# A change to a kernel

A Trainium2 kernel in raw Bass. Each change is traced through the code before it is run; then its result is given, and at the end why.

## The inputs

From the reference program:

~~~python
D_MODEL = 1024
BATCH = 1
SEQ = 1024
DEPTH = 1
MLA_HEADS = 8
QK_NOPE = 64
QK_ROPE = 32
V_HEAD = 64
Q_LORA = 256
KV_LORA = 128
ROPE_THETA = 10000.0
Q_BLOCK = 128
MLA_WIDTH = MLA_HEADS * V_HEAD
RWKV_HEADS = 8
RWKV_HEAD = 64
RWKV_WIDTH = RWKV_HEADS * RWKV_HEAD
DECAY_LORA = 64
A_LORA = 64
GATE_LORA = 128
GN_EPS = 64e-5
N_BRANCHES = 2
MIX_WIDTH = MLA_WIDTH + RWKV_WIDTH
FFN_HIDDEN = 2816
CONV_WIDTH = 3
NORM_EPS = 1e-6
MLA_COLS = Q_LORA + KV_LORA + QK_ROPE
RWKV_COLS = 3 * RWKV_WIDTH + A_LORA + 2 * DECAY_LORA + 2 * GATE_LORA
GATE_COLS = N_BRANCHES * D_MODEL
IN_COLS = MLA_COLS + RWKV_COLS + GATE_COLS
GLA_HEADS = 4
GLA_DK = 64
GLA_DV = 128
GLA_QK_WIDTH = GLA_HEADS * GLA_DK
GLA_WIDTH = GLA_HEADS * GLA_DV
GATE_RANK = 16
GATE_NORMALIZER = 16.0
CHUNK = 64
CONV_WIDTH_2 = D_MODEL // 2
CONV_GROUPS = 8
CONV_K = 3
MIX_WIDTH_2 = GLA_WIDTH + CONV_WIDTH_2
D_FF = int(math.ceil(8 * D_MODEL / 3 / 256) * 256)
COL_Q = GLA_QK_WIDTH
COL_K = GLA_QK_WIDTH
def setup_inputs(seed=0):
    out = dict(first_inputs(seed))
    for name, value in second_inputs(seed + 1).items():
        if name != "x":
            out[name + "_2"] = value
    return out
def setup_inputs(seed=0):
    import zlib
    import numpy as np
    out = dict(_drawn_inputs(seed))
    spreads = {}
    factors = {'q_a_norm_g': 8.0,
     'kv_a_norm_g': 8.0,
     'qn_norm_g': 8.0,
     'qr_norm_g': 8.0,
     'kn_norm_g': 8.0,
     'kr_norm_g': 8.0,
     'w2': 57.617,
     'ln_x_b': 14.53,
     'ffn_conv_b': 4.086,
     'b_gate_2': 8.0,
     'gla_norm_g_2': 24.45,
     'norm2_g_2': 5.06,
     'norm_f_g_2': 8.028,
     'a0': 6.959,
     'k_k': 5.621,
     'k_a': 5.123,
     'ln_x_g': 5.934,
     'norm_ffn_g': 2.739}
    for name, (base, spread) in spreads.items():
        noise = np.random.default_rng([zlib.crc32(name.encode()), seed]).standard_normal(out[name].shape)
        drawn = base * np.exp(spread * noise) if base else spread * noise
        out[name] = __import__('jax').numpy.asarray(drawn.astype(out[name].dtype))
    for name, factor in factors.items():
        out[name] = (out[name] * factor).astype(out[name].dtype)
    return out
~~~

## The kernel

This version passes the check below. Parts that the changes do not touch are left out, as marked.

~~~python
from contextlib import ExitStack
import math
import numpy as np
import concourse.bass as bass
from concourse import mybir
F32 = mybir.dt.float32
I32 = mybir.dt.int32
ACT = mybir.ActivationFunctionType
ALU = mybir.AluOpType
AX = mybir.AxisListType
P = 128
S = 1024
D = 1024
NT = S // P
FF = 2816
NF = FF // P
EPS = 1e-6
GN_EPS = 64e-5
EH = math.exp(-0.5)
SCALE = 1.0 / math.sqrt(96.0)
CONST = ["ident", "SU", "IU", "SL", "IL", "DU", "DL", "OU", "OL", "BD", "TCF", "TCB", "TRI", "REST"]
COLS = [("col", 2), ("invf", 16)]
PCOLS = [("g_mix", 8), ("g_qa", 2), ("g_kva", 1), ("mup", 16), ("mun", 16), ("bg", 16), ("g_ffn", 8),
# ... lines 24 to 45 left out
    def __init__(self, sem):
        self.sem, self.n, self.q, self.seen = sem, 0, [], {}
    def wait(self, *toks):
        for t in toks:
            if t is None:
                continue
            if isinstance(t, list):
                self.wait(*t)
            elif self.seen.get(id(t[0]), 0) < t[1]:
                self.seen[id(t[0])] = t[1]
                self.q.append(lambda e, t=t: e.wait_ge(t[0], t[1]))
    def do(self, fn, *toks):
        self.wait(*toks)
        self.n += 1
        self.q.append(lambda e: fn(e).then_inc(self.sem, 1))
        return (self.sem, self.n)
    def quiet(self, fn, *toks):
        self.wait(*toks)
        self.q.append(lambda e: fn(e))
    def run(self, e):
        for f in self.q:
            f(e)
class Slot:
    def __init__(self, sem, ap=None):
        self.sem, self.n, self.ap, self.free = sem, 0, ap, None
    def dma(self, eng, out, in_, *toks):
        eng.wait(*toks)
        self.n += 16
        eng.q.append(lambda e: e.dma_start(out, in_).then_inc(self.sem, 16))
        return (self.sem, self.n)
def interleave(*gens):
    gens = list(gens)
    while gens:
        for g in list(gens):
            try:
                next(g)
            except StopIteration:
                gens.remove(g)
class K:
    pass
def program(nc, a, out):
    ctx = ExitStack()
    with ctx:
        nsem = [0]
        def sem(name):
            return ctx.enter_context(nc.semaphore(name))
        def sb(name, n):
            return ctx.enter_context(nc.sbuf_tensor(name, [P, n], F32))
        PE, VE, AE, GE, SP = [Eng(sem(f"s_{n}")) for n in ("pe", "ve", "ae", "ge", "sp")]
        def slot(ap=None):
            nsem[0] += 1
            return Slot(sem(f"d{nsem[0]}"), ap)
        X = sb("X", 8192)
        W = sb("W", 4096)
        W1 = sb("W1", 2052)
        NCST = len(CONST) * P + 18
        CS = sb("CS", NCST)
        NPC = sum(n for _, n in PCOLS)
        PC = sb("PC", NPC)
        SM = sb("SM", 1024)
        OTB = sb("OTB", 512)
        def region(st, name, n, dt=F32):
            return st.enter_context(nc.sbuf_tensor(name, [P, n], dt))[:, :]
        FR = mybir.dt.float32r
        room = ExitStack()
        HT, AR, EX = [region(room, n, w) for n, w in (("HT", 8192), ("AR", 22528), ("EX", 4096))]
        ps = ctx.enter_context(nc.psum_tensor("ps", [P, 8, 512], F32))
# ... lines 113 to 120 left out
        def v3(ap, k):
            return ap.rearrange("p (a b) -> p a b", a=k)
        def bc(ap, k):
            return ap.unsqueeze(1).broadcast_to([P, k, ap.shape[1]])
        def bl(ap, k):
            return ap.unsqueeze(2).broadcast_to([P, ap.shape[1], k])
# ... lines 127 to 148 left out
        def release(b, tok, n=1):
            for i in range(n):
                bank_free[b + i] = tok
                bank_held[b + i] = False
        ring = [slot(W[:, i * 1024:(i + 1) * 1024]) for i in range(4)]
        ring_at = [0]
        def load_w(src, n=1024):
            r = ring[ring_at[0] % 4]
            ring_at[0] += 1
            t = r.dma(SP, r.ap[:, 0:n], src, r.free)
            r.free = None
            return r, t
        def mm(o, l, r, start, stop, *toks, mark=False, lax=False):
            f = lambda e: e.matmul(o, l, r, start=start, stop=stop, **({"skip_group_check": True} if lax else {}))
            if mark:
                return PE.do(f, *toks)
            PE.quiet(f, *toks)
        def tr(o, i, *toks, mark=False):
            f = lambda e: e.transpose(o, i, ident)
            if mark:
                return PE.do(f, *toks)
            PE.quiet(f, *toks)
        def act(o, i, f, *toks, **kw):
            return AE.do(lambda e: e.activation(o, i, f, **kw), *toks)
        def tt(o, x, y, op, *toks, eng=None):
            return (eng or VE).do(lambda e: e.tensor_tensor(o, x, y, op), *toks)
        def ts(o, x, s1, s2, o1, o2, *toks, eng=None):
            if s2 is None:
                return (eng or VE).do(lambda e: e.tensor_scalar(o, x, s1, None, o1), *toks)
            return (eng or VE).do(lambda e: e.tensor_scalar(o, x, s1, s2, o1, o2), *toks)
        def stt(o, x, s, y, o1, o2, *toks):
            return VE.do(lambda e: e.scalar_tensor_tensor(out=o, in0=x, scalar=s, in1=y, op0=o1, op1=o2), *toks)
        def red(o, x, *toks, op=ALU.add):
            return VE.do(lambda e: e.tensor_reduce(o, x, AX.X, op), *toks)
        def recip(o, x, *toks):
            return VE.do(lambda e: e.reciprocal(o, x), *toks)
        def cp(eng, o, x, *toks):
            if eng is AE:
                return act(o, x, ACT.Copy, *toks)
            return eng.do(lambda e: e.tensor_copy(o, x), *toks)
        def memset(eng, o, v, *toks):
            return eng.do(lambda e: e.memset(o, v), *toks)
        def last(eng):
            return (eng.sem, eng.n) if eng.n else None
        def all_done():
            return [last(e) for e in (PE, VE, AE, GE)]
        def sm(at, n):
            return SM[:, at:at + n]
        def rstd(o, n, eps, *toks):
            t = ts(o, o, 1.0 / n, eps, ALU.mult, ALU.add, *toks)
            t = act(o, o, ACT.Sqrt, t)
            return recip(o, o, t)
        def transposes(xs, k0, *toks):
            b, fr = acquire()
            for j in range(4):
                tp = tr(ps[:, b, j * P:(j + 1) * P], xs[:, (k0 + j) * P:(k0 + j + 1) * P], fr, *toks, mark=(j == 3))
            return b, tp
        def norm_rows(t, xs, *toks):
            xt = X[:, t * D:(t + 1) * D]
            ss = sm(t, 1)
            tq = act(xs, xt, ACT.Square, *toks, accum_out=ss)
            tq = rstd(ss, D, EPS, tq)
            return ts(xs, xt, ss, None, ALU.mult, None, tq)
# ... lines 212 to 226 left out
        def bg_step():
            if bg[0] is not None and next(bg[0], "end") == "end":
                bg[0] = None
        def need(tok_h, h):
            while isinstance(tok_h, dict) and h not in tok_h:
                assert bg[0] is not None
                bg_step()
            return tok_h[h]
        def start_norm(gain, free):
            ready, tok_h = {}, {}
            tmp = [W1[:, 0:1024], W1[:, 1024:2048]]
            nt = v3(OTB[:, :], 4)
            def run():
                fr = [free, free]
                nt_free = free
                while 0 not in ready:
                    yield
                cur = norm_rows(0, tmp[0], ready[0], free)
                yield
                for t in range(NT):
                    nxt = None
                    if t + 1 in ready:
                        nxt = norm_rows(t + 1, tmp[(t + 1) % 2], ready[t + 1], fr[(t + 1) % 2])
                    for h in range(2):
                        b, tp = transposes(tmp[t % 2], 4 * h, cur)
                        hi, lo = [v3(q, 8)[:, 4 * h:4 * h + 4, t * P:(t + 1) * P] for q in (HH, HL)]
                        te = tt(nt, v3(ps[:, b, :], 4), bl(gain[:, 4 * h:4 * h + 4], P), ALU.mult, tp, nt_free)
                        release(b, te)
                        th = act(hi, nt, ACT.Copy, te, free)
                        nt_free = tt(lo, nt, hi.bitcast(F32), ALU.subtract, th)
                        if t % 4 == 3 and h == 1:
                            tok_h[t // 4] = nt_free
                        if h == 0:
                            yield
                    fr[t % 2] = tp
                    yield
                    if nxt is None and t < NT - 1:
                        while t + 1 not in ready:
                            yield
                        nxt = norm_rows(t + 1, tmp[(t + 1) % 2], ready[t + 1], fr[(t + 1) % 2])
                        yield
                    cur = nxt
            bg[0] = run()
            return ready, tok_h
        HT3 = v3(HT[:, :], 8)
        def feat(src, ncol, tok_h, HT3):
            r, tw = load_w(src)
            w3 = v3(r.ap, 8)
            res = []
            for h in range(2):
                b, fr = acquire()
                for k in range(8):
                    tk = mm(ps[0:ncol, b, :], w3[:, k, 0:ncol], HT3[:, k, h * 512:(h + 1) * 512],
                            k == 0, k == 7, tw, tok_h[h], fr, mark=(k == 7))
                res.append((b, tk))
            r.free = tk
            return res
        xsl = [slot() for _ in range(NT)]
        t_x = [xsl[t].dma(SP, X[:, t * D:(t + 1) * D], a["x"][t * P:(t + 1) * P, :]) for t in range(NT)]
        A = 0
        MC = AR[:, 0:3328]
        CQT = AR[:, 3328:5376]
        CKT = AR[:, 5376:6400]
        WUQ = AR[:, 6400:7936]
        WUKV = AR[:, 7936:8960]
        Q = AR[:, 8960:15104]
        WM = AR[:, 15104:18432]
        tmpn = [AR[:, 18432:19456], AR[:, 19456:20480]]
        s_m = slot()
        t_wm = s_m.dma(SP, v3(WM, 8), a["w_mla"])
        t_wm = s_m.dma(SP, v3(WUQ, 2), a["w_uq"].rearrange("(k p) n -> p k n", p=P))
        t_wm = s_m.dma(SP, WUKV, a["w_ukv"])
        GB = AR[:, 20480:20480 + 192]
        t_wm = s_m.dma(SP, GB[:, 0:64], a["qn_norm_g"].partition_broadcast(P).rearrange("p a n -> p (a n)"))
        t_wm = s_m.dma(SP, GB[:, 64:96], a["qr_norm_g"].partition_broadcast(P).rearrange("p a n -> p (a n)"))
        t_wm = s_m.dma(SP, GB[:, 96:160], a["kn_norm_g"].partition_broadcast(P).rearrange("p a n -> p (a n)"))
        t_wm = s_m.dma(SP, GB[:, 160:192], a["kr_norm_g"].partition_broadcast(P).rearrange("p a n -> p (a n)"))
        POS = AR[:, 20672:20680].bitcast(I32)
        t_wm = s_m.dma(SP, POS, a["pos"])
        AE.wait(t_cst)
        VE.wait(t_cst)
        t_h = norm_first(pc["g_mix"], t_x, tmpn, HT)
        g_d = a["g_d"]
        gst = [slot(W1[:, 512 * i:512 * i + 512]) for i in range(4)]
        def gates_gen():
            i = 0
            for n in range(16):
                r, tw = load_w(a["w_g"][n])
                w3 = v3(r.ap, 8)
                for h in range(2):
                    b, fr = acquire()
                    for k in range(8):
                        tk = mm(ps[:, b, :], w3[:, k, :], HT3[:, k, h * 512:(h + 1) * 512], k == 0, k == 7, tw, t_h[h],
                                fr, mark=(k == 7))
                    r.free = tk
                    st_ = gst[i % 4]
                    te = act(st_.ap, ps[:, b, :], ACT.Sigmoid, tk, st_.free, bias=pc["bg"][:, n:n + 1])
                    release(b, te)
                    st_.free = st_.dma(GE, g_d[n, h], st_.ap, te, st_.free)
                    i += 1
                    yield
        gates = gates_gen()
        def run_gates(n):
            for _ in range(n):
                next(gates, None)
        MC3 = v3(MC, 8)
        WM3 = v3(WM, 8)
        for t in range(NT):
            b, fr = acquire()
            for k in range(8):
                tk = mm(ps[:, b, 0:416], HT3[:, k, t * P:(t + 1) * P], WM3[:, k, :], k == 0, k == 7, t_h[t // 4], t_wm, fr,
                        mark=(k == 7))
            te = cp(AE, MC3[:, t, :], ps[:, b, 0:416], tk)
            release(b, te)
        t_mc = te
        tk_m = tk
        run_gates(4)
        SQ = WM
        SQ3 = v3(SQ, 8)
        tq = tt(SQ, MC, MC, ALU.mult, t_mc, tk_m)
        ss = v3(sm(16, 24), 3)
        tq1 = red(ss[:, 0, :], SQ3[:, :, 0:256], tq)
        tq2 = red(ss[:, 1, :], SQ3[:, :, 256:384], tq)
        tq3 = red(ss[:, 2, :], SQ3[:, :, 384:416], tq)
        ts(ss[:, 0, :], ss[:, 0, :], 1.0 / 256, EPS, ALU.mult, ALU.add, tq1)
        ts(ss[:, 1, :], ss[:, 1, :], 1.0 / 128, EPS, ALU.mult, ALU.add, tq2)
        tq = ts(ss[:, 2, :], ss[:, 2, :], 1.0 / 32, EPS, ALU.mult, ALU.add, tq3)
        tq = act(sm(16, 24), sm(16, 24), ACT.Sqrt, tq)
        tq = recip(sm(16, 24), sm(16, 24), tq)
        tn = None
        for i, (lo, hi) in enumerate(((0, 256), (256, 384), (384, 416))):
            tn = tt(MC3[:, :, lo:hi], MC3[:, :, lo:hi], bl(ss[:, i, :], hi - lo), ALU.mult, tq)
        CQ3 = v3(CQT, 2)
        for t in range(NT):
            b, fr = acquire()
            for j in range(3):
                tk = tr(ps[:, b, j * P:(j + 1) * P], MC3[:, t, j * P:(j + 1) * P], tn, fr, mark=(j == 2))
            te = tt(CQ3[:, :, t * P:(t + 1) * P], v3(ps[:, b, 0:256], 2), bl(pc["g_qa"], P), ALU.mult, tk)
            te = ts(CKT[:, t * P:(t + 1) * P], ps[:, b, 256:384], pc["g_kva"], None, ALU.mult, None)
            release(b, te)
        t_cT = te
        POSF = sm(40, 8)
        ANG, COS, SIN, TMP = [AR[:, 20700 + 128 * i:20828 + 128 * i] for i in range(4)]
        tr0 = cp(VE, POSF, POS, t_wm)
        tr0 = tt(v3(ANG, 8), bl(POSF, 16), bc(cst["invf"], 8), ALU.mult, tr0)
        MAGIC = 12582912.0
        tr0 = ts(TMP, ANG, 1.0 / (2 * math.pi), MAGIC, ALU.mult, ALU.add, tr0)
        tr0 = ts(TMP, TMP, -MAGIC, None, ALU.add, None, tr0)
        C1 = 6.28125
        C2 = float(np.float32(int((2 * math.pi - C1) * 2 ** 20) / 2 ** 20))
        C3 = 2 * math.pi - C1 - C2
        for c in (C1, C2, C3):
            tr0 = stt(ANG, TMP, -c, ANG, ALU.mult, ALU.add, tr0)
        LIM = 3.1415925
        tr0 = ts(ANG, ANG, LIM, -LIM, ALU.min, ALU.max, tr0)
        tr1 = stt(TMP, ANG, -1.0, ANG, ALU.mult, ALU.max, tr0)
        tr1 = ts(TMP, TMP, -1.0, math.pi / 2, ALU.mult, ALU.add, tr1)
        act(SIN, ANG, ACT.Sin, tr0)
        t_rope = act(COS, TMP, ACT.Sin, tr1)
        Q4 = Q.rearrange("p (t h d) -> p t h d", t=8, h=8)
        Q3 = v3(Q, 8)
        KV3 = v3(X[:, :], 8)
        KV4 = X[:, :].rearrange("p (t h d) -> p t h d", t=8, h=8)
        WUQ3 = v3(WUQ, 2)
        for t in range(NT):
            for hh in range(2):
                b, fr = acquire()
                for k in range(2):
                    tk = mm(ps[:, b, 0:384], CQ3[:, k, t * P:(t + 1) * P], WUQ3[:, k, hh * 384:(hh + 1) * 384],
                            k == 0, k == 1, t_cT, fr, mark=(k == 1))
                te = cp(AE, Q3[:, t, hh * 384:(hh + 1) * 384], ps[:, b, 0:384], tk)
                release(b, te)
                b, fr = acquire()
                tk = mm(ps[:, b, :], CKT[:, t * P:(t + 1) * P], WUKV[:, hh * 512:(hh + 1) * 512], True, True, fr,
                        t_cT, mark=True)
                tv = cp(VE, KV3[:, t, hh * 512:(hh + 1) * 512], ps[:, b, :], tk, last(GE))
                release(b, tv)
        t_q, t_kv = te, tv
        s_v = slot()
        for h in range(8):
            t_vd = s_v.dma(GE, a["v_d"][h].rearrange("p (t n) -> p t n", t=8), KV4[:, :, h, 64:128], t_kv)
        run_gates(5)
        SQ = AR[:, 0:4096]
        SQn = SQ.rearrange("p (t h d) -> p t h d", t=8, h=8)
        ssq = [v3(sm(64 + 64 * i, 64), 8) for i in range(3)]
        KR = AR[:, 21300:21556]
        KR3 = v3(KR, 8)
        tkr = tt(KR3, MC3[:, :, 384:416], bc(GB[:, 160:192], 8), ALU.mult, tn, t_wm)
        PE_t = last(PE)
        g3 = lambda ap, o: ap.rearrange("p t h d -> p (t h) d")
        tq = tt(g3(SQn, 0), g3(Q4[:, :, :, 0:64], 0), g3(Q4[:, :, :, 0:64], 0), ALU.mult, t_q, t_kv, tkr, PE_t)
        tq = red(sm(64, 64), g3(SQn, 0), tq)
        SQr = SQ[:, 0:2048].rearrange("p (g d) -> p g d", d=32)
        tq = tt(SQr, g3(Q4[:, :, :, 64:96], 0), g3(Q4[:, :, :, 64:96], 0), ALU.mult, tq)
        tq = red(sm(128, 64), SQr, tq)
        tq = tt(g3(SQn, 0), g3(KV4[:, :, :, 0:64], 0), g3(KV4[:, :, :, 0:64], 0), ALU.mult, tq)
        tq = red(sm(192, 64), g3(SQn, 0), tq)
        ts(sm(64, 64), sm(64, 64), 1.0 / 64, EPS, ALU.mult, ALU.add, tq)
        ts(sm(128, 64), sm(128, 64), 1.0 / 32, EPS, ALU.mult, ALU.add, tq)
        tq = ts(sm(192, 64), sm(192, 64), 1.0 / 64, EPS, ALU.mult, ALU.add, tq)
        tq = act(sm(64, 192), sm(64, 192), ACT.Sqrt, tq)
        run_gates(5)
        tq = recip(sm(64, 192), sm(64, 192), tq)
        qn, qr, kn = g3(Q4[:, :, :, 0:64], 0), g3(Q4[:, :, :, 64:96], 0), g3(KV4[:, :, :, 0:64], 0)
        t1 = tt(qn, qn, bl(sm(64, 64), 64), ALU.mult, tq)
        t2 = tt(qr, qr, bl(sm(128, 64), 32), ALU.mult, tq)
        t3 = tt(kn, kn, bl(sm(192, 64), 64), ALU.mult, tq)
        t1 = tt(qn, qn, bc(GB[:, 0:64], 64), ALU.mult, t1)
        t2 = tt(qr, qr, bc(GB[:, 64:96], 64), ALU.mult, t2)
        t3 = tt(kn, kn, bc(GB[:, 96:160], 64), ALU.mult, t3)
        RA, RB, RC, RD = [AR[:, 1024 * i:1024 * (i + 1)] for i in range(4)]
        def rotate(a4, b4, shp, tok):
            c4, s4 = COS, SIN
            if shp == "q":
                c4 = v3(COS, 8).unsqueeze(2).broadcast_to([P, 8, 8, 16])
                s4 = v3(SIN, 8).unsqueeze(2).broadcast_to([P, 8, 8, 16])
                w = [r.rearrange("p (t h d) -> p t h d", t=8, h=8) for r in (RA, RB, RC, RD)]
            else:
                c4, s4 = v3(COS, 8), v3(SIN, 8)
                w = [v3(r[:, 0:128], 8) for r in (RA, RB, RC, RD)]
            m0 = tt(w[0], a4, c4, ALU.mult, tok, t_rope)
            m1 = tt(w[1], b4, s4, ALU.mult, tok)
            m2 = tt(w[2], b4, c4, ALU.mult, tok)
            m3 = tt(w[3], a4, s4, ALU.mult, tok)
            tt(a4, w[0], w[1], ALU.subtract, m3)
            return tt(b4, w[2], w[3], ALU.add, m3)
        tkr = rotate(KR3[:, :, 0:16], KR3[:, :, 16:32], "k", t3)
        t_qf = rotate(Q4[:, :, :, 64:80], Q4[:, :, :, 80:96], "q", tkr)
        QT = [AR[0:96, 15104 + 1024 * i:16128 + 1024 * i] for i in range(2)]
        KT = [AR[0:96, 17152 + 1024 * i:18176 + 1024 * i] for i in range(2)]
        K96 = [v3(AR[:, 19200 + 768 * i:19968 + 768 * i], 8) for i in range(2)]
        oa_d = a["oa_d"]
        start_att = [t_qf, last(PE)]
        k_free = [None, None]
        t_kr = [cp(VE, K96[i][:, :, 64:96], KR3, start_att) for i in range(2)]
        s_qt = [slot(), slot()]
        q_out = [None, None]
        for h in range(8):
            s_ = h % 2
            K3 = K96[s_]
            tc = [cp(GE, K3[:, :, 0:64], KV4[:, :, h, 0:64], start_att, k_free[s_]), t_kr[s_]]
            toks = []
            for (dst, src) in ((QT[s_], lambda t: Q4[:, t, h, :]), (KT[s_], lambda t: K3[:, t, :])):
                for g in range(2):
                    b, fr = acquire()
                    for j in range(4):
                        tk = tr(ps[0:96, b, j * P:(j + 1) * P], src(4 * g + j), tc, start_att, fr, mark=(j == 3))
                    te = cp(AE if g else VE, dst[:, g * 512:(g + 1) * 512], ps[0:96, b, :], tk, q_out[s_])
                    release(b, te)
                    toks.append(te)
            k_free[s_] = tk
            s_qt[s_].dma(SP, a["qk_d"][h, 0], QT[s_], toks)
            q_out[s_] = s_qt[s_].dma(SP, a["qk_d"][h, 1], KT[s_])
        t_mla = [t_vd] + q_out
        def attention(start):
            QT = [HT[0:96, 2048 * i:2048 * i + 1024] for i in range(2)]
            KT = [HT[0:96, 2048 * i + 1024:2048 * i + 2048] for i in range(2)]
            VH = [v3(HT[:, 4096 + 512 * i:4608 + 512 * i], 8) for i in range(2)]
            PB = [HT[:, 5120 + 1024 * i:6144 + 1024 * i] for i in range(2)]
            OP = HT[:, 7168:8192]
            PT = [W1[:, 1024 * i:1024 * (i + 1)] for i in range(2)]
            s_h = [slot(), slot()]
            h_tok, h_free = {}, [None, None]
            s_oa = slot()
            att = {}
            pb_free, pt_free = [None, None], [None, None]
            fr_o = {"op": None, "ot": None}
            def load(h):
                x = h % 2
                s_h[x].dma(SP, QT[x], a["qk_d"][h, 0], start, h_free[x])
                s_h[x].dma(SP, KT[x], a["qk_d"][h, 1])
                h_tok[h] = s_h[x].dma(SP, VH[x], a["v_d"][h].rearrange("p (t n) -> p t n", t=8))
            def a_scores(i):
                h, q = divmod(i, 8)
                b, fr = acquire(2)
                for j in range(2):
                    tk = mm(ps[:, b + j, :], QT[h % 2][:, q * P:(q + 1) * P], KT[h % 2][:, j * 512:(j + 1) * 512],
                            True, True, h_tok[h], fr, mark=(j == 1))
                m, nb, rs = sm(256 + i % 4, 1), sm(264 + i % 4, 1), sm(272 + i % 4, 1)
                src = ps[:, b:b + 2, :].rearrange("p a b -> p (a b)")
                tm = red(m, src, tk, op=ALU.max)
                tm = ts(nb, m, -SCALE, None, ALU.mult, None, tm)
                te = act(PB[i % 2], src, ACT.Exp, tm, pb_free[i % 2], bias=nb, scale=SCALE, accum_out=rs)
                release(b, te, 2)
                att[i] = te
            def a_transp(i):
                b, fr = acquire(2)
                for j in range(8):
                    tk = tr(ps[:, b + j // 4, (j % 4) * P:(j % 4 + 1) * P], PB[i % 2][:, j * P:(j + 1) * P],
                            att[i], fr, mark=(j in (3, 7)))
                    if j == 3:
                        tk0 = tk
                pb_free[i % 2] = tk
                t0 = cp(AE, PT[i % 2][:, 0:512], ps[:, b, :], tk0, pt_free[i % 2])
                t1 = cp(AE, PT[i % 2][:, 512:1024], ps[:, b + 1, :], tk, pt_free[i % 2])
                release(b, t0)
                release(b + 1, t1)
                att[i] = [att[i], t0, t1]
            def a_pv(i):
                h, q = divmod(i, 8)
                b, fr = acquire()
                for j in range(8):
                    tk = mm(ps[:, b, 0:64], PT[i % 2][:, j * P:(j + 1) * P], VH[h % 2][:, j, :], j == 0, j == 7,
                            att[i], fr, mark=(j == 7))
                pt_free[i % 2] = tk
                if q == 7:
                    h_free[h % 2] = tk
                rs = sm(272 + i % 4, 1)
                tq = recip(rs, rs, att[i])
                dst = v3(OP, 8)[:, q, (h % 2) * 64:(h % 2) * 64 + 64]
                te = ts(dst, ps[:, b, 0:64], rs, None, ALU.mult, None, tq, tk, fr_o["op"])
                release(b, te)
                if i % 16 == 15:
                    pr = h // 2
                    for g in range(2):
                        b, fr = acquire()
                        for j in range(4):
                            tk = tr(ps[:, b, j * P:(j + 1) * P], OP[:, (4 * g + j) * P:(4 * g + j + 1) * P], te, fr,
                                    mark=(j == 3))
                        tw = cp(VE, OTB[:, :], ps[:, b, :], tk, fr_o["ot"])
                        release(b, tw)
                        fr_o["ot"] = s_oa.dma(GE, oa_d[pr * P:(pr + 1) * P, 512 * g:512 * g + 512], OTB[:, :], tw)
                    fr_o["op"] = tk
            load(0)
            yield
            for i in range(64 + 2):
                if i % 8 == 2 and i // 8 + 1 < 8:
                    load(i // 8 + 1)
                if i < 64:
                    a_scores(i)
                    yield
                if 1 <= i <= 64:
                    a_transp(i - 1)
                    yield
                if i >= 2:
                    a_pv(i - 2)
                    yield
            t_att.append(fr_o["ot"])
        t_att = []
        done = all_done() + t_mla
        for e in (PE, VE, AE, GE):
            e.wait(done)
        U = AR[:, 0:12288]
        U3 = v3(U, 8)
        UL = [AR[:, 12288 + 1024 * i:13312 + 1024 * i] for i in range(4)]
        BCT = AR[:, 16384:19456]
        KKB, KAB, RKB, A0B, W0F, W0B = [BCT[:, 512 * i:512 * (i + 1)] for i in range(6)]
        LW = AR[:, 19456:20480]
        A2W, W2B = LW[:, 0:512], LW[:, 512:1024]
        s_b = slot()
        rows = [(KKB, a["k_k"][0:1, :]), (KAB, a["k_a"][0:1, :]), (RKB, a["r_k"][0:1, :]), (A0B, a["a0"][0:1, :]),
                (W0F, a["w0"][0:1, :]), (W0B, a["w0"][1:2, :])]
        for dst, src in rows:
            t_b = s_b.dma(SP, dst, src.partition_broadcast(P).rearrange("p a n -> p (a n)"), done)
        t_b = s_b.dma(SP, A2W[0:64, :], a["a2"])
        t_b = s_b.dma(SP, A2W[64:128, :], a["w2"][0:64, :])
        t_b = s_b.dma(SP, W2B[0:64, :], a["w2"][64:128, :])
        RAW = [X[:, 1100 * i:1100 * i + 1026] for i in range(2)]
        U1 = [X[:, 2200 + 1024 * i:3224 + 1024 * i] for i in range(2)]
        U2 = [X[:, 4300 + 1024 * i:5324 + 1024 * i] for i in range(2)]
        C0 = sm(280, 16)
        tc0 = tt(C0, pc["mup"], pc["mun"], ALU.add)
        tc0 = ts(C0, C0, -1.0, 1.0, ALU.mult, ALU.add, tc0)
        for i in range(2):
            memset(VE, RAW[i][:, 0:1], 0.0)
            tz = memset(VE, RAW[i][:, 1025:1026], 0.0)
        raw_free, u2_free = [None, None], [None, None]
        pend = []
        def fin_shift(ft, n, dst, tok):
            s = ft % 2
            for g in range(2):
                b, fr = acquire()
                for j in range(4):
                    tk = tr(ps[:, b, j * P:(j + 1) * P], U2[s][:, (4 * g + j) * P:(4 * g + j + 1) * P], tok, fr,
                            mark=(j == 3))
                te = cp(AE, U3[:, 4 * g:4 * g + 4, ft * P:(ft + 1) * P], v3(ps[:, b, :], 4), tk)
                release(b, te)
            u2_free[s] = tk
        for ft in range(16):
            n = 64 if ft == 13 else 128
            s = ft % 2
            res = feat(a["w_rw"][ft], n, t_h, HT3)
            for h, (b, tk) in enumerate(res):
                te = cp(AE, RAW[s][0:n, 1 + 512 * h:513 + 512 * h], ps[0:n, b, :], tk, raw_free[s])
                release(b, te)
            t1 = act(U1[s][0:n, :], RAW[s][0:n, 1:1025], ACT.Copy, te, tc0, raw_free[s], scale=C0[0:n, ft:ft + 1])
            t2 = stt(U1[s][0:n, :], RAW[s][0:n, 0:1024], pc["mup"][0:n, ft:ft + 1], U1[s][0:n, :], ALU.mult, ALU.add,
                     t1, tz)
            dst = U2[s] if ft < 12 else UL[ft - 12]
            t3 = stt(dst[0:n, :], RAW[s][0:n, 2:1026], pc["mun"][0:n, ft:ft + 1], U1[s][0:n, :], ALU.mult, ALU.add,
                     t2, u2_free[s] if ft < 12 else None)
            raw_free[s] = t3
            if pend:
                fin_shift(*pend.pop())
            if ft < 12:
                pend.append((ft, n, dst, t3))
            elif ft == 12:
                tl = act(dst[64:128, :], dst[64:128, :], ACT.Tanh, t3)
            elif ft == 13:
                tl = act(dst[0:64, :], dst[0:64, :], ACT.Tanh, t3)
            else:
                tl = act(dst, dst, ACT.Sigmoid, t3)
        t_ul = [tl, t3]
        t_u = te
        t_u = last(AE)
        names = ["r", "k2", "v", "kkn", "b", "sgf", "sgb"]
        rw_d = a["rw_d"]
        RN = sm(300, 64)
        RN3 = v3(RN, 8)
        BS = sm(364, 64)
        BS3 = v3(BS, 8)
        CT = sm(428, 128)
        CT3 = v3(CT, 8)
        KT0, KT1 = X[:, 0:512], X[:, 512:1024]
        VE.wait(t_u, t3, last(PE))
        VE.wait(t_b)
        for t in range(NT):
            tq = tt(KT0, U3[:, t, 512:1024], KKB, ALU.mult, last(VE))
            tq = tt(KT0, KT0, KT0, ALU.mult, tq)
            tq = red(RN3[:, t, :], v3(KT0, 8), tq)
        tq = act(RN, RN, ACT.Sqrt, tq)
        tq = ts(RN, RN, 1e-12, None, ALU.max, None, tq)
        tq = recip(RN, RN, tq)
        t_rn = ts(RN, RN, -1.0, None, ALU.mult, None, tq)
        run_gates(2)
        wb = [[X[:, 1024 + 3584 * i + 512 * j:1536 + 3584 * i + 512 * j] for j in range(7)] for i in range(2)]
# ... lines 653 to 655 left out
        for t in range(NT):
# ... lines 657 to 673 left out
            t1 = stt(bb, kkn, -1.0, aa, ALU.mult, ALU.mult, t1, t_a)
            t2 = stt(tm, aa, -1.0, KAB, ALU.add, ALU.mult, t_a)
            t2 = stt(k2, tm, 1.0, k_, ALU.add, ALU.mult, t2)
            t3 = tt(tm, r_, RKB, ALU.mult, t2)
            t3 = tt(tm, tm, k2, ALU.mult, t3)
            t3 = red(BS3[:, t, :], v3(tm, 8), t3)
            b, fr = acquire()
            for d, (sg, tsg) in enumerate(((sgf, t_f), (sgb, t_g))):
# ... lines 682 to 686 left out
            ss_ = s_st[s]
            for j, (src, tok) in enumerate(((r_, t_u), (k2, t2), (v_, t_u), (kkn, t1), (bb, t1), (sgf, t_f), (sgb, t_g))):
                tw = ss_.dma(GE, rw_d[t, j], src, tok, fre)
            st_free[s] = [tw, t3, tk]
            st_all[t] = tw
            run_gates(2)
        GG = sm(556, 64)
# ... lines 694 to 709 left out
        GS = [UL[2], UL[3]]
        spaces = [[AR[:, 0:14336], EX[:, 0:4096]], [X[:, 0:8192], AR[:, 16384:22528], W[:, 0:4096]]]
        def allocator(regions):
            left = [[r, 0] for r in regions]
            def take(n):
                for x in left:
                    if x[0].shape[1] - x[1] >= n:
                        o = x[0][:, x[1]:x[1] + n]
                        x[1] += n
                        return o
                raise RuntimeError("no room")
            return take
        o_d = a["o_d"]
        o_marks = [{}, {}]
        MU, VR = sm(620, 128), sm(748, 128)
        t_vr = {}
        def stream(d):
            take = allocator(spaces[d])
            M4 = take(2048).rearrange("p (h c n) -> p h c n", h=4, c=4)
            ART = take(1024).rearrange("p (q c n) -> p q c n", q=4, c=2)
            BT, KT = v3(take(1024), 8), v3(take(1024), 8)
            E = [take(512) for _ in range(3)]
# ... lines 732 to 738 left out
            XA, XB = [v3(take(512), 4) for _ in range(2)]
            zv = lambda z: z.rearrange("p h n -> p (h n)").rearrange("p (c h n) -> p c h n", c=2, h=4)
            ZA, ZB = zv(Dn), zv(DT)
            QT_, PT_ = v3(take(256), 2), v3(take(256), 2)
            SS = v3(take(512), 4)
            OB = take(512)
# ... lines 745 to 747 left out
            TC = cst["TCF"] if d == 0 else cst["TCB"]
# ... lines 749 to 753 left out
            o_free = e2_free = None
            b4 = lambda n: bc(cst[n], 4)
            for z in (BT, KT):
                memset(GE, z, 0.0)
            t_zero = last(GE)
            def batch(lhs, rhs, *toks):
                b, fr = acquire()
                for h in range(4):
                    tk = mm(ps[:, b, h * P:(h + 1) * P], lhs[:, h, :], rhs[:, h, :], True, True, fr, *toks,
                            mark=(h == 3))
                return b, v3(ps[:, b, :], 4), tk
            def apply(lhs, z, *toks):
                b, fr = acquire()
                pv = ps[:, b, :].rearrange("p (c h n) -> p c h n", c=2, h=4)
                for h in range(4):
                    tk = mm(pv[:, :, h, :], lhs[:, h, :], z[:, :, h, :], True, True, fr, *toks, mark=(h == 3))
                return b, pv, tk
            def load(i, free):
                t = i if d == 0 else 7 - i
                for dst, jj in ((sg, 5 + d), (r_, 0), (k2, 1), (kkn, 3), (bb, 4)):
                    t1 = s_ld.dma(SP, dst, rw_d[t, jj], free)
                return t1, s_v[i % 2].dma(SP, vb[i % 2], rw_d[t, 2], v_free[i % 2])
            for i in range(8):
# ... lines 777 to 784 left out
                t1 = act(E[1], ps[:, b, :], ACT.Exp, te, scale=EH)
                t2 = act(E[2], E[2], ACT.Exp, te, scale=-EH)
                release(b, t1)
                yield
                for u in range(2):
                    c = slice(256 * u, 256 * u + 256)
                    t_A = tt(Z0[u][:, 0, :, :], v3(kkn[:, c], 4), v3(E[2][:, c], 4), ALU.mult, t2, t_ld)
                t_B = tt(Bt, bb, E[1], ALU.mult, t1, t_ld, eng=GE)
                pt = [t_A, tt(Rt, r_, E[0], ALU.mult, t0, t_ld), t_B,
                      tt(Kt, k2, E[1], ALU.mult, t_B, eng=GE)]
                tT = []
                az = lambda p: Z0[p // 2][:, 0, 2 * (p % 2):2 * (p % 2) + 2, :].rearrange("p h n -> p (h n)")
                for n, (src, dst) in enumerate(((None, ART[:, :, 0, :]), (Rt, ART[:, :, 1, :]), (Bt, BT), (Kt, KT))):
# ... lines 798 to 803 left out
                    else:
                        eng = AE if n == 3 else VE
                        cp(eng, dst[0:64, 0::2, :], v3(ps[0:64, b, :], 4), tk, t_zero)
                        te = cp(eng, dst[64:128, 1::2, :], v3(ps[64:128, b, :], 4))
                    release(b, te)
                    tT.append(te)
# ... lines 810 to 813 left out
                for u in range(2):
                    tM = []
                    for h in range(4):
# ... lines 817 to 821 left out
                        ta = tt(M4[:, h, :, :].rearrange("p (a c) n -> p a (c n)", a=2), v3(ps[:, b, :], 2),
                                bc(mask2, 2), ALU.mult, tk)
                        release(b, ta)
                        tM.append(ta)
# ... lines 826 to 841 left out
                    tDn = tt(Dn, An, b4(dN), ALU.mult, tA)
                    tX = tt(XA, DT, b4("ident"), ALU.add, tDT, tA, eng=GE)
                    b, pv, tk = batch(DT, Dn, tDT, tDn)
                    t2 = cp(AE, D2, pv, tk)
                    release(b, t2)
                    b, pv, tk = batch(Dn, DT, tDT, tDn)
                    t2T = cp(VE, D2T, pv, tk)
                    release(b, t2T)
                    yield
                    b, pv, tk = batch(D2T, D2, t2, t2T)
                    t4 = cp(AE, D4, pv, tk)
                    release(b, t4)
                    b, pv, tk = batch(D2, D2T, t2, t2T)
                    t4T = cp(AE, D4T, pv, tk)
                    release(b, t4T)
# ... lines 857 to 910 left out
                    for q in range(2):
                        p = 2 * u + q
                        tk = mm(ps[:, b, q * P:(q + 1) * P], ZB[:, 0, 2 * q:2 * q + 2, :].rearrange("p h n -> p (h n)"), Bt[:, p * P:(p + 1) * P],
                                True, True, fr, mark=(q == 1))
                    tP = tt(PT_, v3(ps[:, b, 0:256], 2), bc(cst["BD"], 2), ALU.mult, tk)
                    release(b, tP)
                    tP = tt(PT_, PT_, bc(ident, 2), ALU.add, tP, eng=GE)
                    yield
                    b, fr = acquire()
# ... lines 920 to 945 left out
                o3, e3 = v3(OB, 8), v3(E[2], 8)
                t1 = red(mu, o3, tO)
                t1 = ts(mu, mu, 1.0 / 64, None, ALU.mult, None, t1)
                tO = tt(o3, o3, bl(mu, 64), ALU.subtract, t1)
                t1 = tt(e3, o3, o3, ALU.mult, tO, eng=GE)
                e2_free = t_vr[d, t] = red(vr, e3, t1)
                o_marks[d][t] = s_o.dma(GE, o_d[d, t], OB, tO)
                o_free = [o_marks[d][t], t1]
        LG, LB_ = W1[:, 0:512], W1[:, 512:1024]
        G2 = [W1[:, 1024:1536], W1[:, 1536:2048]]
        GT = [slot(HT[:, 4096 + 512 * i:4608 + 512 * i]) for i in range(4)]
        WO = [slot(HT[:, 6144 + 512 * i:6656 + 512 * i]) for i in range(4)]
# ... lines 958 to 969 left out
            def load(n):
                r = WO[n % 4]
                return r, r.dma(SP, r.ap, a["w_o"][n][:, 0:512], r.free)
            def gate(i):
                g = GT[i % 4]
                return g, g.dma(SP, g.ap, g_d[i // 2, i % 2], g.free)
# ... lines 976 to 995 left out
        def attention_and_loads():
            yield from attention(done)
            next(oa_pass)
# ... lines 999 to 1007 left out
        OF = [X[:, 0:4096], X[:, 4096:8192]]
        VV = AR[:, 0:4096]
# ... lines 1010 to 1019 left out
        SQT = AR[:, 6144:10240]
# ... lines 1021 to 1023 left out
        OBT = AR[:, 10240:14336]
        OBT3 = v3(OBT, 4)
        class Mix:
            def __getitem__(self, key):
                p, k, n = key
                o = (AR[:, 16384 + 1024 * k:17408 + 1024 * k] if k < 6 else EX[:, 1024 * (k - 6):1024 * (k - 5)])
                return o[p, n]
        MIX3 = Mix()
        def group_norm():
            tb_free = [None, None]
            for t in range(NT):
                bon = SQT[:, 0:512]
                acc = SQT[:, 512 + 512 * (t % 2):1024 + 512 * (t % 2)]
                tb = tt(v3(bon, 8), v3(VV[:, t * 512:(t + 1) * 512], 8), bl(BS3[:, t, :], 64), ALU.mult, last(VE), t_of[t],
                        eng=GE)
                tb = tt(bon, bon, LB_, ALU.add, tb, eng=GE)
                for d in range(2):
                    b, fr = acquire()
# ... lines 1042 to 1061 left out
        TY = [W1[:, 512 * i:512 * i + 512] for i in range(4)]
        room.close()
        HH, HL, WS = [region(ctx, n, w, FR) for n, w in (("HH", 8192), ("HL", 8192), ("WS", 4096))]
# ... lines 1065 to 1070 left out
            def load(n):
                g = GT[n % 4]
                return g, g.dma(SP, g.ap, g_d[8 + n, h], g.free)
# ... lines 1074 to 1106 left out
        def add_x(t, nh, b, tk):
            xt = X[:, t * D + nh * 512:t * D + nh * 512 + 512]
            te = tt(xt, xt, b, ALU.add, tk, t_xr[t])
            if nh == 1:
                ready[t] = te
            return te
        class Split:
            def __init__(self, WS, free):
                self.WS, self.at, self.free = WS, 0, [free, free]
                self.ahead, self.todo = [], []
            def one(self):
                if not self.todo:
                    return
                src, n = self.todo.pop(0)
                r, tw = load_w(src, n)
                s = self.at % 2
                self.at += 1
                hi, lo = self.WS[:, s * 2048:s * 2048 + n], self.WS[:, s * 2048 + 1024:s * 2048 + 1024 + n]
                t1 = act(hi, r.ap[:, 0:n], ACT.Copy, tw, self.free[s])
                t2 = tt(lo, r.ap[:, 0:n], hi.bitcast(F32), ALU.subtract, t1)
                r.free = t2
                self.ahead.append((s, hi, lo, t2))
            def take(self):
                if not self.ahead:
                    self.one()
                return self.ahead.pop(0)
            def next(self):
                x = self.take()
                self.one()
                return x
# ... lines 1137 to 1180 left out
        def ffn_weights(wg, wu, wd):
            for f0, nf in ((0, 12), (12, 10)):
                for f in range(f0, f0 + nf):
                    sp.todo += [(wg[f], 1024), (wu[f], 1024)]
                sp.todo += [(wd[nh, f0 // 2 + q], 1024) for tg in range(2) for nh in range(2) for q in range(nf // 2)]
# ... lines 1186 to 1194 left out
        def ffn(conv, t_h, then):
            start = [last(PE), last(VE), last(AE), last(GE)]
            room = ExitStack()
            HA = v3(region(room, f"HA{int(conv)}", 12288), 12)
            SA = region(room, f"SA{int(conv)}", 2048, FR)
# ... lines 1200 to 1219 left out
            def featr():
                res = []
                for _ in featr_steps(sp, HH3, HL3, t_h, res):
                    pass
                return res
# ... lines 1225 to 1310 left out
        def then_norm(free):
            ready, tok = start_norm(pc["g_n1"], free)
            t_x1.update(h=tok, ready=ready)
            return ready
# ... lines 1315 to 1317 left out
        AR = region(room, "AR_b", 14336)
        start = [last(PE), last(VE), last(AE), last(GE)]
        QK, V2, OC, ZL = AR[:, 0:4096], AR[:, 4096:8192], AR[:, 8192:12288], AR[:, 12288:14336]
        QK3, V23, OC3, ZL3 = v3(QK, 8), v3(V2, 8), v3(OC, 4), v3(ZL, 8)
        WAG = OC[:, 0:512]
        PA = OC[:, 512:1536]
        ZT = OC[:, 1536:3584]
# ... lines 1325 to 1330 left out
        GP = X[:, 0:4096]
        GP3 = v3(GP, 8)
        xat = [4096]
        def xb(n):
            xat[0] += n
            return X[:, xat[0] - n:xat[0]]
        GN = xb(128)
        x_free, t_gn = [], []
        t_gp = {}
        def ev2(t, nh, b, tk):
# ... lines 1341 to 1350 left out
            te = tt(dst, dst, b, ALU.mult, te)
            t_gp[t, 2] = tt(v3(dst, 4), v3(dst, 4), bc(GN, 4), ALU.mult, te, t_gn, eng=GE)
            return te
        tokmajor3(sp, 8, 3, HH3, HL3, t_h, ev2)
# ... lines 1355 to 1375 left out
        t1 = stt(ZT, ZL, -1.0, ZL, ALU.mult, ALU.max, te)
        t1 = act(ZT, ZT, ACT.Exp, t1, scale=-1.0)
        t1 = act(ZT, ZT, ACT.Ln, t1, bias=1.0)
        t_la = stt(ZL, ZL, 0.0, ZT, ALU.min, ALU.subtract, t1)
        UC, CC = W1[:, 0:1026], W1[:, 1026:2050]
# ... lines 1381 to 1406 left out
        QKT, ST, SG, TS = [xb(512) for _ in range(4)]
        GD = sm(876, 32)
        RS2 = sm(908, 32)
        def gla():
            t_sg = memset(VE, SG, 0.0, x_free)
# ... lines 1412 to 1414 left out
            for t in range(NT):
# ... lines 1416 to 1420 left out
                t1 = act(Enb, ps[:, b, 0:256], ACT.Exp, scale=-1.0 / 16)
                t2 = act(Er, ps[:, b, 256:512], ACT.Exp, scale=1.0 / 16)
                release(b, t2)
                b, fr = acquire()
                for q in range(2):
# ... lines 1426 to 1432 left out
                m1 = tt(ki, kk, Enb, ALU.mult, t1)
                m2 = stt(ks0, kk, cst["col"][:, 0:1], Er, ALU.mult, ALU.mult, t2, s_free)
                m3 = stt(ks1, kk, cst["col"][:, 1:2], Er, ALU.mult, ALU.mult, t2)
                e_free = m3
                yield
# ... lines 1438 to 1453 left out
                for h in range(2):
                    t_st = tt(ST3[:, h::2, :], v3(ps[:, (b0, b1)[h], 0:256], 2), bc(cst["TRI"], 2), ALU.mult, tk,
                              st_free)
                    release((b0, b1)[h], t_st)
# ... lines 1458 to 1486 left out
                release(bo, te)
                t1 = act(ST, og, ACT.Square, te, t_mst)
                rs = RS2[:, 4 * t:4 * t + 4]
                t1 = red(rs, ST3, t1)
                st_free = t1
                t1 = rstd(rs, 128, EPS, t1)
# ... lines 1493 to 1514 left out
        def add2(t, nh, b, tk):
            xt = X[:, t * D + nh * 512:t * D + nh * 512 + 512]
            te = tt(xt, xt, b, ALU.add, tk, t_xr[t])
            if nh == 1:
                ready[t] = te
            return te
# ... lines 1521 to 1523 left out
        def then_out(free):
            NFB = W1[:, 1024:2048]
# ... lines 1526 to 1528 left out
            def run():
                for t in range(NT):
                    while t not in ready:
                        yield
                    xt = X[:, t * D:(t + 1) * D]
                    ss = sm(940 + t, 1)
                    tq = act(W1[:, 0:1024], xt, ACT.Square, ready[t], free,
                             last(AE), accum_out=ss)
                    tq = rstd(ss, D, EPS, tq)
# ... lines 1538 to 1551 left out
        def _(e):
            PE.run(e)
        @block.vector
        def _(e):
            VE.run(e)
        @block.scalar
        def _(e):
            AE.run(e)
        @block.gpsimd
        def _(e):
            GE.run(e)
        @block.sync
        def _(e):
            SP.run(e)
def kernel(**inputs):
# ... lines 1567 to 1570 left out
    def feat(w, n=P):
        return asc(w.reshape(8, P, -1, n).transpose(2, 1, 0, 3).reshape(-1, P, 8 * n))
    def tok(w):
        k, n = w.shape
        return asc(w.reshape(k // 256, 2, P, n // 512, 512).transpose(3, 0, 2, 1, 4).reshape(n // 512, k // 256, P, 1024))
    def cols(v):
        return v.reshape(-1, P).T
# ... lines 1578 to 1608 left out
    for n, v in ins.items():
        v = asc(v)
        arrays[f"in_{n}"] = v
        a[n] = nc.dram_tensor(f"in_{n}", v.shape, mybir.dt.from_np(v.dtype), kind="ExternalInput").ap()
    a["oa_d"] = nc.dram_tensor("oa_d", [512, 1024], F32, kind="Internal").ap()
    a["qk_d"] = nc.dram_tensor("qk_d", [8, 2, 96, 1024], F32, kind="Internal").ap()
    a["v_d"] = nc.dram_tensor("v_d", [8, P, 512], F32, kind="Internal").ap()
    a["x_d"] = nc.dram_tensor("x_d", [8, P, 1024], F32, kind="Internal").ap()
    a["g_d"] = nc.dram_tensor("g_d", [16, 2, P, 512], F32, kind="Internal").ap()
    a["rw_d"] = nc.dram_tensor("rw_d", [8, 7, P, 512], F32, kind="Internal").ap()
    a["o_d"] = nc.dram_tensor("o_d", [2, 8, P, 512], F32, kind="Internal").ap()
    out = nc.dram_tensor("out_0", [1024, 1024], F32, kind="ExternalOutput").ap()
# ... lines 1621 to 1624 left out
~~~

## The check

Each version is built for the chip and then run in the instruction-level simulator with its race detector on. The run must end, and the outputs must be finite and agree with the reference within bounds. A version can fail by a data race, a semaphore race, a deadlock, NaN or inf, wrong values, a read of memory that it has not written, or a refusal by the build. The simulator fills memory that was never written with NaN and refuses most reads of bytes that still belong to an earlier tile.

## Change 1, to the kernel above

~~~diff
--- before.py
+++ after.py
@@ -414,13 +414,14 @@
         tkr = tt(KR3, MC3[:, :, 384:416], bc(GB[:, 160:192], 8), ALU.mult, tn, t_wm)
         PE_t = last(PE)
         g3 = lambda ap, o: ap.rearrange("p t h d -> p (t h) d")
-        tq = tt(g3(SQn, 0), g3(Q4[:, :, :, 0:64], 0), g3(Q4[:, :, :, 0:64], 0), ALU.mult, t_q, t_kv, tkr, PE_t)
-        tq = red(sm(64, 64), g3(SQn, 0), tq)
-        SQr = SQ[:, 0:2048].rearrange("p (g d) -> p g d", d=32)
-        tq = tt(SQr, g3(Q4[:, :, :, 64:96], 0), g3(Q4[:, :, :, 64:96], 0), ALU.mult, tq)
-        tq = red(sm(128, 64), SQr, tq)
-        tq = tt(g3(SQn, 0), g3(KV4[:, :, :, 0:64], 0), g3(KV4[:, :, :, 0:64], 0), ALU.mult, tq)
-        tq = red(sm(192, 64), g3(SQn, 0), tq)
+        SQk = AR[:, 15104:19200].rearrange("p (g d) -> p g d", d=64)
+        SQr = EX[:, 0:2048].rearrange("p (g d) -> p g d", d=32)
+        t1 = act(g3(SQn, 0), g3(Q4[:, :, :, 0:64], 0), ACT.Square, t_q, t_kv, tkr, PE_t)
+        t2 = act(SQr, g3(Q4[:, :, :, 64:96], 0), ACT.Square)
+        t3 = act(SQk, g3(KV4[:, :, :, 0:64], 0), ACT.Square)
+        red(sm(64, 64), g3(SQn, 0), t1)
+        red(sm(128, 64), SQr, t2)
+        tq = red(sm(192, 64), SQk, t3)
         ts(sm(64, 64), sm(64, 64), 1.0 / 64, EPS, ALU.mult, ALU.add, tq)
         ts(sm(128, 64), sm(128, 64), 1.0 / 32, EPS, ALU.mult, ALU.add, tq)
         tq = ts(sm(192, 64), sm(192, 64), 1.0 / 64, EPS, ALU.mult, ALU.add, tq)
@@ -433,7 +434,6 @@
         t3 = tt(kn, kn, bl(sm(192, 64), 64), ALU.mult, tq)
         t1 = tt(qn, qn, bc(GB[:, 0:64], 64), ALU.mult, t1)
         t2 = tt(qr, qr, bc(GB[:, 64:96], 64), ALU.mult, t2)
-        t3 = tt(kn, kn, bc(GB[:, 96:160], 64), ALU.mult, t3)
         RA, RB, RC, RD = [AR[:, 1024 * i:1024 * (i + 1)] for i in range(4)]
         def rotate(a4, b4, shp, tok):
             c4, s4 = COS, SIN
@@ -464,7 +464,8 @@
         for h in range(8):
             s_ = h % 2
             K3 = K96[s_]
-            tc = [cp(GE, K3[:, :, 0:64], KV4[:, :, h, 0:64], start_att, k_free[s_]), t_kr[s_]]
+            tc = [tt(K3[:, :, 0:64], KV4[:, :, h, 0:64], bc(GB[:, 96:160], 8), ALU.mult, start_att, k_free[s_], eng=GE),
+                  t_kr[s_]]
             toks = []
             for (dst, src) in ((QT[s_], lambda t: Q4[:, t, h, :]), (KT[s_], lambda t: K3[:, t, :])):
                 for g in range(2):
~~~

### Trace

1. Hunks in order.
   - Hunk 1 moves three squares from VE to AE. Outputs are `SQn` (AR 0:4096), `SQr` (now EX 0:2048) and `SQk` (now AR 15104:19200). Reductions stay on VE into `sm(64,64)`, `sm(128,64)` and `sm(192,64)`.
   - Hunk 2 deletes the VE product of `kn` with `GB[:, 96:160]`, so `t3` now names the `sm(192, 64)` product.
   - Hunk 3 replaces the GE copy into `K3[:, :, 0:64]` by a GE `tensor_tensor` that multiplies by `bc(GB[:, 96:160], 8)`, once per head, for h = 0 to 7.
   No PSUM bank, semaphore or DRAM tensor changes.

2. Hunk 1, shapes. `Q4[:, :, :, 0:64]` becomes [P, 64, 64] and `SQn` matches it with 8·8·64 = 4096 columns. `Q4[:, :, :, 64:96]` becomes [P, 64, 32], and EX 0:2048 split with d=32 is [P, 64, 32]. `SQk` is 19200 − 15104 = 4096 columns, split as [P, 64, 64]. Each reduction gives 64 values. AE may read and write SBUF, so the operands are legal.

3. Does the first square overwrite something still needed? AR 0:4096 holds MC (0:3328) and the head of CQT (3328:5376). MC's last VE reader is `tkr`, and PE readers of MC and CQT are covered by `PE_t`. The new act waits `t_q, t_kv, tkr, PE_t`. Closed by that wait list.

4. Is `SQk` free? AR 15104:18432 was WM, read by PE and then reused as the first `SQ`, which VE wrote and reduced. AR 18432:19456 was `tmpn`, used in `norm_first`, whose lines are left out; its consumers finish before the HT matmuls, which `PE_t` follows. VE's earlier work lies below `tkr` on the same counter. AE waited both before its first square, and its queue is FIFO. Q ends at 15104, so it does not overlap. EX has no earlier user in the printed lines. Nothing is found wrong here.

5. Can the reductions see stale squares? The first waits `t1`, the second `t2`, the third `t3`, all AE counts. The three `ts` calls follow: the first takes `tq`, the third reduction's VE token, which is above the other two on the same in-order counter. The Sqrt act waits the last `ts`, so all three segments are complete. The in-place VE writes to `qn`, `qr` and `kn` come after VE has waited AE's `t3`, so AE has finished reading them. Hunk 1 holds.

6. Hunk 2: what went with the deleted line? `rotate(KR3..., "k", t3)` used to wait a VE token above the gain products for q; now `t3` is below them. The k rotation touches KR3, COS, SIN and the first 128 columns of RA to RD. KR3 was written at `tkr`, already complete, and the `SQn` reductions are complete too. The q rotation waits the returned `tkr`, which is above the `qr` gain product `t2`. `t_qf` is higher still, so `qn` and `kn` are complete at `start_att`. The ordering survives.

7. Arithmetically, the gain for k-nope must now be supplied in hunk 3. `bc(GB[:, 96:160], 8)` is [P, 8, 64], the same shape as `K3[:, :, 0:64]` and `KV4[:, :, h, 0:64]`. GE accesses only SBUF here, which is allowed. Each head is multiplied once because the result goes to K3, not back to KV4.

8. Who writes the bytes of `GB[:, 96:160]` before these reads? `GB = AR[:, 20480:20480 + 192]`, so the gain is AR 20576:20640, loaded by SP before `t_wm`. Its arrival is ordered: VE waited `t_wm` for `tkr`, and GE waits `t_qf`. The question is whether it still stands after `start_att`. Previously its last reader was the deleted VE line.

9. `K96 = [v3(AR[:, 19200 + 768 * i:19968 + 768 * i], 8) for i in range(2)]`. For i = 0 the range is 19200:19968, clear of GB. For i = 1 it is 19968:20736, which contains all of GB, 20480:20672. In K96[1], row t starts at 19968 + 96t:
   - t = 6 starts at 20544. Its columns 0:64 are 20544:20608 and its columns 64:96 are 20608:20640.
   - The gain 20576:20640 therefore has its first 32 values under K96[1][:, 6, 32:64] and its last 32 values exactly under K96[1][:, 6, 64:96].

10. Writers of the second half: `t_kr = [cp(VE, K96[i][:, :, 64:96], KR3, start_att) for i in range(2)]`. With t_qf = VE count N, these copies are counts N+1 and N+2. Copy N+2 writes AR 20608:20640 with rotated KR values.
    Reader: h = 0 on GE, `tt(K3[:, :, 0:64], ..., bc(GB[:, 96:160], 8), ALU.mult, start_att, k_free[s_], eng=GE)`. `start_att` is VE ≥ N and last PE; `k_free[0]` is None. `t_kr[s_]` stands in the list `tc`, outside the call, so it holds PE's transposes and not the GE instruction.

11. Could an edge in the other direction order them? The VE copy waits only `start_att`, which names no GE event. Earlier GE waits concern gates and the v_d stores, all before count N. The Trainium skill's overview says engines are independent and synchronise only through semaphores, so the VE write of 20608:20640 and the GE read of the same bytes are unordered. The finding is a race at h = 0, on every build.

12. Later trips, briefly. At h = 1 the GE instruction writes K96[1][:, :, 0:64], whose row 6 covers 20544:20608, over gain values 0:32 at 20576:20608, while using them as an input. By h = 2 the gain is k-nope products followed by KR values. So h = 2 to 7 multiply by wrong numbers, even if the first head happened to win. h = 7 is the same. `kn_norm_g` being scaled by 8.0 only makes the difference larger. The values are finite SBUF data, so no NaN follows from this.

13. SQk against the later QT and KT (15104:19200): their writes wait `tk` from PE, which waited `t_qf`, above the SQk reduction. Closed. ANG's head 20700:20736 under K96[1] is dead once `t_rope` has been waited.

14. Weighing. Hunk 1's moves and the token change in hunk 2 hold. Hunk 3 revives a read of GB after its bytes have been given to K96[1]. The unordered VE write against the GE read at h = 0 is met first and does not depend on schedule. Wrong k values for later heads would follow behind it. The forecast is a data race report.

Verdict before the run: it fails with a data race (chance of passing: 2 in 100).

### Result

The version failed with a data race.

~~~text
RaceCondition: Single-core race (core 0)
WRITE(AR) without proper synchronization with prior op READ(AR) which is Pool instruction #28, but this WRITE is only synchronized with Pool instructions through #4.
Prior Instruction I-25674 :  PL TensorTensor wait:S[s_pe]>=78 out=[dt.float32@AR_set+19200:[[22528, 128], [96, 8], [1, 64]]] in=[dt.float32@X_set:[[8192, 128], [1024, 8], [1, 64]], dt.float32@AR_set+20576:[[22528, 128], [0, 8], [1, 64]]] op=AluOpType.mult  update:S[s_ge]++1
Current Instruction I-17018 : DVE TensorCopy out=[dt.float32@AR_set+20032:[[22528, 128], [96, 8], [1, 32]]] in=[dt.float32@AR_set+21300:[[22528, 128], [1, 256]]]  update:S[s_ve]++1
~~~

## Trying a fix

Steps 9 to 12 found this: I-25674 is head 0's Pool read of the gain at AR 20576, I-17018 the `t_kr` copy into K96[1] from 20032. A wait would still leave step 12's overwriting. GB needs bytes outside K96[1]: 21556:21748, past KR.

~~~diff
--- before.py
+++ after.py
@@ -297,5 +297,5 @@
         t_wm = s_m.dma(SP, v3(WUQ, 2), a["w_uq"].rearrange("(k p) n -> p k n", p=P))
         t_wm = s_m.dma(SP, WUKV, a["w_ukv"])
-        GB = AR[:, 20480:20480 + 192]
+        GB = AR[:, 21556:21556 + 192]
         t_wm = s_m.dma(SP, GB[:, 0:64], a["qn_norm_g"].partition_broadcast(P).rearrange("p a n -> p (a n)"))
         t_wm = s_m.dma(SP, GB[:, 64:96], a["qr_norm_g"].partition_broadcast(P).rearrange("p a n -> p (a n)"))
~~~

All four gain loads and every reader follow the name GB, so K96[1] at 19968:20736 no longer meets the gain for any head. The new range starts where KR ends and stops at 21748, inside AR's 22528 columns; no printed line of this phase uses it, and later users wait `done`. GE reaches the load through `t_qf`, after VE's wait on `t_wm`. What remains is a fault in the moved squares hidden by the first report, such as an unprinted user of EX, which looks unlikely. Chance of passing: 91 in 100.

The patched version passed the check.

The run confirms that with GB at AR 21556:21748 the check finds no race and the values agree; the patched version was not run on a chip. It tests the three hunks together, so none is proven alone. The patch cures the fault: it adds no wait and gives up no overlap and no part of the change, only 192 spare columns. Other free columns above KR would serve as well.

## Why change 1 failed

The deciding rule is that a write must be ordered after the last read of the bytes it replaces, on whichever engine that read runs. It comes from the message, and the Trainium skill's overview also says that engines synchronise only through semaphores.

Before the change the overlap was harmless: the gain's last reader was the VE product of `kn`, earlier on VE than `t_qf`, and the VE copies wait for `t_qf` through `start_att`. A chip would be harmed too: besides the race, the h = 1 multiply itself overwrites gain values, so h = 2 to 7 would multiply by wrong gains under any ordering (not run).

The trace in hindsight. The forecast was right. Steps 9 and 10 decided it, and both hold: the two column ranges, then the wait list of the VE copy. Step 4's claims about `tmpn` and EX rested in part on left-out lines, `norm_first` among them; the passing run raises no objection to either. The second fault, in step 12, the gain overwritten by K96[1]'s own products from h = 1 on, is real in the code and absent from the patched version; no run shows it alone. The message bears out step 11: the VE write was synchronized with Pool only through instruction #4, and the multiply is #28.

To carry over. When a change moves the last read of a carved buffer region past a point where another view reuses its columns, compute both column ranges. Check that each write into the shared columns is ordered after the moved read, for example by a direct wait or through a chain of waits, and that no write destroys data that a later read still needs.
